# A change to a kernel

A Trainium2 kernel in raw Bass. Each change is traced through the code before it is run; then its result is given, and at the end why.

## The inputs

From the reference program:

~~~python
D_MODEL = 1024
BATCH = 1
SEQ = 256
DEPTH = 2
HEAD_DIM = 64
N_HEADS = D_MODEL // HEAD_DIM
SB_HEADS = N_HEADS // 4
DIL_HEADS = N_HEADS - SB_HEADS
DIL_PATTERNS = ((128, 1), (512, 4), (2048, 16))
DIL_GROUP_HEADS = DIL_HEADS // len(DIL_PATTERNS)
OUT_WIDTH = (SB_HEADS + DIL_GROUP_HEADS) * HEAD_DIM
BLOCK = 128
N_BUCKETS = 32
MAX_DISTANCE = 2048
D_FF = 2816
RWKV_HEAD = 64
RWKV_HEADS = D_MODEL // RWKV_HEAD
D_DECAY_LORA = 64
D_AAA_LORA = 64
D_GATE_LORA = 160
NORM_EPS = 1e-6
GN_EPS = 64e-5
NEG_INF = -1e30
N_EVEN = (DEPTH + 1) // 2
N_ODD = DEPTH // 2
D_PLE = 256
D_POOL = 512
D_CONV = D_MODEL - D_POOL
POOL_WINDOWS = (2, 4, 8, 16)
N_POOL_GROUPS = len(POOL_WINDOWS)
POOL_GROUP_DIM = D_POOL // N_POOL_GROUPS
CONV_WIDTH = 31
D_IN_PROJ = D_POOL + 2 * D_CONV
D_FF_DENSE = 2816
N_EXPERTS = 8
TOP_K = 2
D_FF_EXPERT = 3584
N_DENSE = (DEPTH + 1) // 2
N_MOE = DEPTH // 2
DEEPNORM_ALPHA = (2.0 * DEPTH) ** 0.25
DEEPNORM_BETA = (8.0 * DEPTH) ** -0.25
def setup_inputs(seed=0):
    out = dict(first_inputs(seed))
    for name, value in second_inputs(seed + 1).items():
        if name != "x":
            out[name + "_2"] = value
    return out
def setup_inputs(seed=0):
    import zlib
    import numpy as np
    out = dict(_drawn_inputs(seed))
    spreads = {}
    factors = {'attn_q_norm': 7.901,
     'attn_k_norm': 7.716,
     'rw_w1': 8.0,
     'rw_w2': 8.0,
     'rw_a2': 2.903,
     'rw_kk': 80.579,
     'rw_lnx_b': 8.0,
     'pool_scale_2': 23.347,
     'conv_b_2': 6.582,
     'conv_ln_g_2': 27.573,
     'conv_ln_b_2': 29.994}
    for name, (base, spread) in spreads.items():
        noise = np.random.default_rng([zlib.crc32(name.encode()), seed]).standard_normal(out[name].shape)
        drawn = base * np.exp(spread * noise) if base else spread * noise
        out[name] = __import__('jax').numpy.asarray(drawn.astype(out[name].dtype))
    for name, factor in factors.items():
        out[name] = (out[name] * factor).astype(out[name].dtype)
    return out
~~~

## The kernel

This version passes the check below. Parts that the changes do not touch are left out, as marked.

~~~python
from contextlib import ExitStack
import numpy as np
import concourse.bass as bass
from concourse import mybir
F32 = mybir.dt.float32
F32R = mybir.dt.float32r
ALU = mybir.AluOpType
ACT = mybir.ActivationFunctionType
AX_X = mybir.AxisListType.X
P = 128
D = 1024
T = 256
KT = D // P
TT = T // P
# ... lines 15 to 18 left out
UNIT = KT * CHUNK
HEAD = 64
# ... lines 21 to 33 left out
POOL_WINDOWS = (2, 4, 8, 16)
# ... lines 35 to 38 left out
RAW_SLOTS = 3
MORE_SLOTS = 2
MORE_RAW_AT = 9 * KT * T
AFTER_MIXES = {("rw_wo", 3): ("rw_wv", 3, 4), ("ffn_w_gate", 33): ("rw_wk", 3, 7), ("ffn_w_up", 33): ("rw_wr", 3, 8)}
# ... lines 43 to 68 left out
def constant_arrays():
    row, col = np.arange(P)[:, None], np.arange(P)[None, :]
    c = np.zeros((P, N_CONST), np.float32)
    def put(name, value):
        at = CONST_AT[name]
# ... lines 74 to 85 left out
    before = (row < col).astype(np.float32)
    stick = np.concatenate([before, np.ones((P, P), np.float32), before], axis=1)
    dil = []
    for tile in range(TT):
        keys = np.arange(P * (tile + 1))[None, :]
# ... lines 91 to 102 left out
    count = np.stack([1.0 / np.minimum(t + 1.0, w) for w in POOL_WINDOWS]).astype(np.float32)
    count = np.broadcast_to(count.reshape(1, -1), (P, 4 * T))
# ... lines 105 to 116 left out
    def several(name, first, n, split=True):
# ... lines 118 to 156 left out
class Track:
    def __init__(self, semaphore):
        self.semaphore, self.value, self.count, self.counted = semaphore, {}, 0, False
    def step(self, name):
        self.count += 1
        if self.counted:
            assert self.value[name] == self.count, (name, self.value[name], self.count)
        else:
            assert name not in self.value, name
            self.value[name] = self.count
        return self.semaphore, 1
    def at(self, name):
        return self.semaphore, self.value[name] if self.counted else 1
    def recount(self):
        self.count, self.counted = 0, True
class Uncounted:
# ... lines 173 to 175 left out
    scalar_tensor_tensor = tensor_copy = tensor_reduce = reciprocal = memset = wait_ge = then_inc = silent
# ... lines 177 to 183 left out
class Kernel:
    def __init__(self, nc, ctx, dram, out):
# ... lines 186 to 208 left out
        at = nc.sbuf_base
        self.xn = sb("normed_T", KT * T)
        other_hi = nc.alloc_sbuf_tensor_at("other_source_hi", [P, KT * T], F32R, offset=at)
        at = nc.sbuf_base
# ... lines 213 to 215 left out
        self.arena = sb("arena", ARENA)
# ... lines 217 to 221 left out
        self.std, self.rstd, self.mean = sb("std", T), sb("rstd", T), sb("mean", T)
        self.crowded = sb("crowded", 1, mybir.dt.int32)
        self.bank = [ctx.enter_context(nc.psum_tensor(f"bank{i}", [P, 512], F32)) for i in range(8)]
        more = [self.arena[:, MORE_RAW_AT + i * UNIT:MORE_RAW_AT + (i + 1) * UNIT] for i in range(MORE_SLOTS)]
# ... lines 226 to 243 left out
        self.rw_mm, self.rw_act, self.rw_dve = track("rwkv_lora_done"), track("rwkv_evicted"), track("rwkv_mixed")
# ... lines 245 to 249 left out
        self.pair_fin = [track(f"pair{i}_finished") for i in range(PAIRS)]
# ... lines 251 to 271 left out
    def place_units(self):
        first = min(n for n, (name, _, _) in enumerate(self.stream) if name.startswith("exp_"))
        self.first_wide = first
        turn = [RAW_SLOTS + i for i in range(MORE_SLOTS)] + [(first - len(AFTER_MIXES) + i) % RAW_SLOTS for i in range(RAW_SLOTS)]
        self.slot, self.landing, self.before = [], [], []
        held = [[] for _ in self.raw_slots]
        placed = 0
        for n, (name, i, _) in enumerate(self.stream):
# ... lines 280 to 297 left out
    def col(self, name, i=0):
        return self.param[:, PARAM_AT[name] + i:PARAM_AT[name] + i + 1]
    def con(self, name):
        at = CONST_AT[name]
        return self.const[:, at:at + dict(CONSTS)[name]]
# ... lines 303 to 307 left out
        at = slice((j % HALVES) * HALF, (j % HALVES + 1) * HALF)
# ... lines 309 to 319 left out
        before = [j for j, (m, _) in enumerate(k.halves) if m < n]
# ... lines 321 to 345 left out
def mm(k, dst, lhsT, rhs, start, stop, shared=False):
    return k.pe.matmul(dst, lhsT, rhs, start=start, stop=stop, skip_group_check=shared)
def mm3(k, dst, w, at, src, src_at, start, stop, shared, moving_weights=False):
    for i, (a, b) in enumerate(((0, 0), (0, 1), (1, 0))):
        lhsT, rhs = (src[b][:, src_at], w[a][:, at]) if moving_weights else (w[a][:, at], src[b][:, src_at])
        ins = mm(k, dst, lhsT, rhs, start and i == 0, stop and i == 2, shared)
# ... lines 352 to 369 left out
        ins = mm(k, k.bank[bank][:, 0:T], k.con("ones"), blk(k.sq, i), i == 0, i == n_k - 1)
    ins.then_inc(*k.norm_sums.step((f, "square")))
def root_scalar(k, f, bank, n, eps):
    k.act.wait_ge(*k.norm_sums.at((f, "square")))
    k.act.activation(k.std[:, :], k.bank[bank][:, 0:T], ACT.Sqrt, bias=k.con(eps),
                     scale=1.0 / n).then_inc(*k.norm_roots.step((f, "std")))
def root_vector(k, f):
    k.dve.wait_ge(*k.norm_roots.at((f, "std")))
    k.dve.reciprocal(k.rstd[:, :], k.std[:, :]).then_inc(*k.normed.step((f, "rstd")))
    k.dve.wait_ge(*k.normed.at((f, "rstd")))
# ... lines 380 to 387 left out
        ins = mm(k, k.bank[bank][:, 0:T], k.con("ones"), blk(z, i), i == 0, i == n_k - 1)
# ... lines 389 to 406 left out
def norm_to_x_scalar(k, f, z, gain, bias, layer):
    layer_norm_scalar(k, f, z, 4, KT)
    for i in range(KT):
        k.act.wait_ge(*k.normed.at((f, "scaled", i)))
        k.act.activation(blk(k.x, i), blk(z, i), ACT.Identity, bias=k.col(bias, layer * KT + i),
                         scale=1.0).then_inc(*k.x_normed.step((f, i)))
# ... lines 413 to 417 left out
def source_from_norm_scalar(k, fill, f, z, bias, layer, high):
    for i in range(KT):
        k.act.wait_ge(*k.normed.at((f, "scaled", i)))
        k.act.activation(high(i), blk(z, i), ACT.Identity, bias=k.col(bias, layer * KT + i),
                         scale=1.0).then_inc(*k.src_hi.step((fill, i)))
    for i in range(KT):
        k.act.activation(blk(k.x, i), blk(z, i), ACT.Identity, bias=k.col(bias, layer * KT + i),
                         scale=1.0).then_inc(*k.x_normed.step((f, i)))
# ... lines 426 to 449 left out
def ffn_tensor(k, f, tr, names, first, n, late=False):
    gate_name, up_name, down_name = names
    for i in range(n):
        banks = unit_banks(k, i)
        for part, name in ((0, gate_name), (1, up_name)):
            for s in range(2):
                j = k.half[name, first + i, s]
                k.pe.wait_ge(k.w_ready, j + 1)
                for b in range(2):
                    if s == 0 and i >= 2:
                        k.pe.wait_ge(*tr.hidden.at((f, i - 1, b, ("gate_sum", "bank")[part])))
                    if part == 1 and s == 0 and i == 1 and b == 1 and late:
                        k.pe.wait_ge(*k.norm_roots.at((f, "std")))
# ... lines 463 to 471 left out
        if late and i == 0:
            k.pe.wait_ge(k.consts_landed, 16)
            k.pe.wait_ge(*k.square_sum.at((f, 1)))
            mm(k, k.bank[7][:, 0:T], k.con("ones"), blk(k.sq, 0), True, True).then_inc(*k.norm_sums.step((f, "square")))
# ... lines 476 to 492 left out
def ffn_scalar(k, f, tr, names, first, n, late=False):
    gate_name, up_name, down_name = names
    def silus(i):
        for b in range(2):
            piece = blk(k.act_buf, 2 * (i % 2) + b)
            k.act.wait_ge(*tr.hidden.at((f, i, b, "gate" if late else "gate_sum")))
            k.act.activation(piece, piece, ACT.Silu).then_inc(*tr.gates.step((f, i, b, "silu")))
    def low(i, b, tile, part):
        bank = unit_banks(k, i)[b][part]
        k.act.copy(blk(tile, 2 * (i % 2) + b), bank[:, T:2 * T]).then_inc(*tr.gates.step((f, i, b, ("gate", "up")[part])))
# ... lines 503 to 527 left out
def ffn_vector(k, f, tr, names, first, n, late=False):
    gate_name, up_name, down_name = names
    def rooted(i, b, tile, before, name):
        j = 2 * (i % 2) + b
        k.dve.wait_ge(*tr.hidden.at((f, i, b, before)))
        k.dve.tensor_tensor(blk(tile, j), blk(tile, j), k.rstd[:, :], ALU.mult).then_inc(*tr.hidden.step((f, i, b, name)))
    def total(i, b, tile, part, name):
        piece = blk(tile, 2 * (i % 2) + b)
        k.dve.wait_ge(*tr.gates.at((f, i, b, ("gate", "up")[part])))
# ... lines 537 to 591 left out
def half_ffn_scalar(k, which, before):
    f = f"half{which}"
    for i in range(KT):
# ... lines 595 to 603 left out
        k.act.activation(blk(k.source[0], i), blk(k.x, i), ACT.Copy,
                         scale=k.col("ffn_norm", which * KT + i)).then_inc(*k.src_hi.step((f, i)))
# ... lines 606 to 633 left out
def project_tensor(k, name, i, bank, fill=None, tokens_first=False, between=None):
# ... lines 635 to 664 left out
        self.Q, self.K, self.V = k.arena[:, 0:A], k.arena[:, A:2 * A], k.arena[:, 2 * A:3 * A]
        at = 3 * A
        self.bias = k.arena[:, at:at + GROUP_HEADS * N_GROUPS * N_LOGIT]
# ... lines 668 to 676 left out
        self.slot = [self.work[:, 8 * T + i * cols:8 * T + (i + 1) * cols] for i in range(4)]
# ... lines 678 to 698 left out
def attention_tensor(k):
    a = AttentionTiles(k)
    for i in range(12):
# ... lines 702 to 714 left out
        for u in NORM_AFTER.get(i, ()):
            if u >= 5:
                k.pe.wait_ge(*k.at_act.at(("root", u - 2)))
# ... lines 718 to 747 left out
    at = slice((MERGED_AT + 2 * u + s) * T, (MERGED_AT + 2 * u + s + 1) * T)
    for c in blocks:
        ins = mm3(k, k.bank[OUT_BANKS[c // 2]][:, (c % 2) * T:(c % 2 + 1) * T], k.weights(j), slice(c * P, (c + 1) * P),
                  k.source, at, u == 0 and s == 0 and c % 2 == 0, u == 1 and s == 1, True)
# ... lines 752 to 756 left out
    bank = k.bank[SUMS_BANK]
# ... lines 758 to 760 left out
        ins = mm(k, bank[:, T + tt:T + tt + 1], k.sq[:, tt * P:(tt + 1) * P], k.con("ones")[:, 0:1], True, True)
    ins.then_inc(*k.norm_sums.step(("attn", "square")))
def stick_scores_tensor(k, a, h):
    rows, block, bank = slice(HEAD * (h % 2), HEAD * (h % 2) + HEAD), h // 2, k.bank[h]
# ... lines 765 to 771 left out
    bank, plus, between = k.bank[h], a.slot[h][:, N_LOGIT:2 * N_LOGIT], a.slot[h][:, 2 * N_LOGIT:3 * N_LOGIT]
# ... lines 773 to 779 left out
    rows, bank, wt = slice(HEAD * (h % 2), HEAD * (h % 2) + HEAD), k.bank[h], a.slot[h][:, 3 * N_LOGIT:4 * N_LOGIT]
# ... lines 781 to 826 left out
def attention_scalar(k):
# ... lines 828 to 833 left out
    k.act.mul(a.minus, k.con("ident"), -1.0).then_inc(*k.at_act.step("minus"))
    for i in range(12):
        split_hi(k, "attn_w_in", i, 0)
        if i == 3:
            for h in range(SB_HEADS):
                soft = a.slot[h][:, 0:N_LOGIT]
                k.act.wait_ge(*k.at_act.at(("exp", h)))
                k.act.activation(soft, soft, ACT.Ln, bias=k.con("one"), scale=1.0).then_inc(*k.at_act.step(("ln", h)))
# ... lines 842 to 848 left out
        bank = k.bank[unit_bank(i)]
# ... lines 850 to 864 left out
        if i == 2:
# ... lines 866 to 869 left out
            for h in range(SB_HEADS):
                soft = a.slot[h][:, 0:N_LOGIT]
                k.act.wait_ge(*k.at_act.at(("abs", h)))
                k.act.activation(soft, soft, ACT.Exp, scale=-1.0).then_inc(*k.at_act.step(("exp", h)))
# ... lines 874 to 878 left out
        for u in NORM_AFTER.get(i, ()):
            if u >= 5:
                k.act.wait_ge(*k.at_dve.at(("root", u - 2)))
            k.act.wait_ge(*k.at_mm.at(("head_sum", u)))
            k.act.activation(a.norm_tiles(u)[0], k.bank[6 + u % 2][:, :], ACT.Sqrt, scale=1.0 / HEAD)\
                .then_inc(*k.at_act.step(("root", u)))
# ... lines 885 to 923 left out
def attention_vector(k):
# ... lines 925 to 930 left out
    for i in range(12):
# ... lines 932 to 949 left out
        if i == 11:
            k.dve.wait_ge(*k.at_pool.at("bias"))
            dilated_logits_vector(k, a, 0)
        split_lo(k, "attn_w_in", i, 1)
        if i == 1:
            root_vector(k, "attn")
            k.dve.wait_ge(*k.norm_roots.at(("attn", "std_of_token")))
            k.dve.reciprocal(a.rstd_of_token, a.std_of_token).then_inc(*k.normed.step(("attn", "rstd_of_token")))
# ... lines 958 to 964 left out
        for u in NORM_AFTER.get(i, ()):
            s_s, s_r = a.norm_tiles(u)
            unit = a.unit(u)
            k.dve.wait_ge(*k.at_act.at(("root", u)))
            k.dve.reciprocal(s_r, s_s).then_inc(*k.at_dve.step(("root", u)))
            k.dve.wait_ge(*k.at_dve.at(("root", u)))
# ... lines 971 to 1010 left out
def dilated_share_vector(k, a, j):
    for tt in (1, 0):
# ... lines 1013 to 1015 left out
        k.dve.reciprocal(small[:, 3:4], small[:, 2:3]).then_inc(*k.at_dve.step(("inverse", j, tt)))
        k.dve.wait_ge(*k.at_dve.at(("inverse", j, tt)))
        k.dve.tensor_scalar(w4[:, 0:width], w4[:, 0:width], small[:, 3:4], None, ALU.mult)\
            .then_inc(*k.at_dve.step(("share", j, tt)))
def attention_gpsimd(k):
# ... lines 1021 to 1028 left out
        ins = k.pool.tensor_tensor(piece, piece, masked, ALU.add)
    ins.then_inc(*k.at_pool.step("bias"))
    squares_gpsimd(k, "attn")
    k.pool.wait_ge(*k.normed.at(("attn", "least_square")))
    for u in range(3, 9):
        square = head_square(k, u).rearrange("p (b t) -> p b t", b=2)
        least = a.least_square.rearrange("p (o t) -> p o t", o=1).to_broadcast([P, 2, T])
        k.pool.wait_ge(*k.at_act.at(("unit", u)))
        k.pool.tensor_tensor(square, square, least, ALU.add).then_inc(*k.at_pool.step(("squares", u)))
class RwkvTiles:
    def __init__(self, k):
        A = KT * T
        self.ld, self.r, self.kx, self.a = (k.arena[:, i * A:(i + 1) * A] for i in range(4))
        self.g = k.arena[:, 5 * A:6 * A]
        self.xx = self.bonus = k.arena[:, 6 * A:7 * A]
        self.VN = k.arena[:, 10 * A:11 * A]
        self.xm = {MIX_W: self.VN, MIX_A: self.g, MIX_K: k.arena[:, 7 * A:8 * A], MIX_G: self.VN,
                   MIX_R: k.arena[:, 8 * A:9 * A], MIX_V: k.arena[:, 4 * A:5 * A]}
        at = 9 * A
        self.lora = k.arena[:, at:at + 4 * T]
        at += 4 * T
        self.WC = k.arena[:, at:at + KT * T // RW_CHUNK]
        at += KT * T // RW_CHUNK
# ... lines 1052 to 1057 stand in the diff
        self.v = [k.act_buf[:, 2 * i * T:2 * (i + 1) * T] for i in range(2)]
        self.homes = [(w[:, 0:A], w[:, A:2 * A]) for w in (k.w_hi_scratch[:, :], k.w_lo_scratch[:, :])]
        self.ar = k.arena[:, 0:2 * A].rearrange("p (w x) -> p w x", w=2)
MIX_R, MIX_W, MIX_K, MIX_V, MIX_A, MIX_G = range(6)
PAIRS = 2
UNITS = KT // PAIRS
ROUNDS = 26
# ... lines 1065 to 1075 stand in the diff
def claim_bank(k, use):
    n = RW_USES.index(use)
    if n >= 4:
# ... lines 1079 to 1084 stand in the diff
            k.pe.wait_ge(*k.rw_act.at(earlier))
    return use_bank(k, use)
def unit_of(tile, u):
    return tile[:, 2 * u * T:(2 * u + 2) * T]
def steps(program, n):
    for _ in range(n):
        next(program)
        yield
def rwkv_project_tensor(k, t, use, name, u, which):
    w = k.raw_unit(name, u)
    k.pe.wait_ge(*k.landed(k.unit[name, u]))
    bank = claim_bank(k, (use, u))
    for j in range(2):
        for kt in range(KT):
# ... lines 1099 to 1105 left out
def key_norm_tensor(k, t, u):
    k.pe.wait_ge(*k.rw_pre_act.at(("squares", u)))
    bank = claim_bank(k, ("norm", u))
    for i in range(2 * TT):
        ins = mm(k, bank[:, 2 * i:2 * i + 2], t.kk2[:, i * P:(i + 1) * P], k.con("head_ones")[:, 0:P:HEAD], True, True)
    ins.then_inc(*k.rw_mm.step(("norm", u)))
def key_inverse_tensor(k, t, u):
    k.pe.wait_ge(*k.rw_pre_dve.at(("inverse", u)))
    bank = claim_bank(k, ("inv", u))
    for i in range(2 * TT):
        ins = mm(k, bank[:, i * P:(i + 1) * P], t.tmp[:, i * P:(i + 1) * P], k.con("ident"), True, True)
    ins.then_inc(*k.rw_mm.step(("inv", u)))
def bonus_tensor(k, t, u):
    k.pe.wait_ge(*k.rw_pre_dve.at(("rk", u)))
    bank = claim_bank(k, ("bonus", u))
# ... lines 1121 to 1126 stand in the diff
    for j in range(2):
        for s in range(TT):
            ins = k.pe.transpose(bank[:, (2 * j + s) * P:(2 * j + s + 1) * P],
                                 blk(t.v[u % 2], j)[:, s * P:(s + 1) * P], k.con("ident"))
    ins.then_inc(*k.rw_mm.step(("turn", u)))
def gate_out_tensor(k, t):
# ... lines 1133 to 1135 left out
    for c in range(0, KT, 2):
        bank = claim_bank(k, ("gate", c // 2))
        for j in range(2):
            for i in range(2):
                ins = mm(k, bank[:, j * T:(j + 1) * T], w[:, i * D + (c + j) * P:i * D + (c + j + 1) * P],
                         t.lora[:, (2 + i) * T:(3 + i) * T], i == 0, i == 1)
                if i == 1 and j == 1:
                    ins.then_inc(*(k.raw_taken.step(("gate_out", 0)) if c == KT - 2 else k.rw_mm.step(("gate", c // 2))))
                yield
def wo_tensor(k, t, u, blocks):
    w = k.raw_unit("rw_wo", u)
    if 0 in blocks:
        k.pe.wait_ge(*k.landed(k.unit["rw_wo", u]))
        claim_bank(k, ("wo", u))
    for kt in blocks:
        k.pe.wait_ge(*k.pair_fin[kt % PAIRS].at((kt, "out")))
        for j in range(2):
            ins = mm(k, use_bank(k, ("wo", u))[:, j * T:(j + 1) * T], w[:, kt * CHUNK + j * P:kt * CHUNK + (j + 1) * P],
                     blk(t.r, kt), kt == 0 and j == 0, kt == KT - 1, True)
            if kt == KT - 1 and j == 1:
                ins.then_inc(*k.raw_taken.step(("rw_wo", u)))
            yield
def dense_tensor(k, t, p):
    u = p + 1
    if u < UNITS:
        keys = rwkv_project_tensor(k, t, "K", "rw_wk", u, MIX_K)
        yield from steps(keys, 4)
    bonus_tensor(k, t, p)
    yield
# ... lines 1165 to 1170 stand in the diff
        rate = rwkv_project_tensor(k, t, "R", "rw_wr", u, MIX_R)
        yield from steps(rate, KT)
        key_norm_tensor(k, t, u)
        yield
        yield from rate
        key_inverse_tensor(k, t, u)
# ... lines 1177 to 1183 stand in the diff
    squares_tensor(k, "rwkv", 4, KT)
    k.pe.wait_ge(*k.norm_roots.at(("rwkv", "std")))
    w_in, w_out = k.raw_unit("lora_in", 0, P, 2 * KT * HEAD), k.raw_unit("lora_out", 0, HEAD, 2 * D)
    k.pe.wait_ge(*k.landed(k.unit["lora_in", 0]))
    for i, which in enumerate((MIX_W, MIX_A)):
        for kt in range(KT):
            k.pe.wait_ge(*k.rw_dve.at((which, kt)))
            ins = mm(k, use_bank(k, ("lora", i))[0:HEAD, 0:T], w_in[:, (i * KT + kt) * HEAD:(i * KT + kt + 1) * HEAD],
                     blk(t.xm[which], kt), kt == 0, kt == KT - 1)
        ins.then_inc(*(k.rw_mm.step(("lora", 0)) if i == 0 else k.raw_taken.step(("lora_in", 0))))
    for _ in rwkv_project_tensor(k, t, "K", "rw_wk", 0, MIX_K):
        pass
    k.pe.wait_ge(*k.landed(k.unit["lora_out", 0]))
    for i in range(2):
        k.pe.wait_ge(*k.rw_act.at(("lora", i)))
        for c in range(0, KT, 2):
            n = 4 * i + c // 2
            bank = claim_bank(k, ("out", n))
            for j in range(2):
                ins = mm(k, bank[:, j * T:(j + 1) * T], w_out[:, i * D + (c + j) * P:i * D + (c + j + 1) * P],
                         t.lora[0:HEAD, i * T:(i + 1) * T], True, True)
            ins.then_inc(*(k.raw_taken.step(("lora_out", 0)) if n == 7 else k.rw_mm.step(("out", n))))
    for _ in rwkv_project_tensor(k, t, "gate_in", "gate_in", 0, MIX_G):
        pass
    key_norm_tensor(k, t, 0)
    for _ in rwkv_project_tensor(k, t, "R", "rw_wr", 0, MIX_R):
        pass
    values = rwkv_project_tensor(k, t, "V", "rw_wv", 0, MIX_V)
    for _ in steps(values, KT):
        pass
    key_inverse_tensor(k, t, 0)
    for _ in values:
        pass
    for p in range(UNITS):
        pairs = [pair_tensor(k, t, PAIRS * p + i, i) for i in range(PAIRS)]
        dense = dense_tensor(k, t, p)
# ... lines 1220 to 1231 stand in the diff
    k.act.wait_ge(*k.raw_taken.at(("rw_wv", u)))
    k.act.copy(t.v[u % 2], use_bank(k, ("V", u))[:, :]).then_inc(*k.rw_act.step(("V", u)))
def turned_scalar(k, t, u):
    k.act.wait_ge(*k.rw_mm.at(("turn", u)))
    k.act.copy(unit_of(t.VN, u), use_bank(k, ("turn", u))[:, :]).then_inc(*k.rw_act.step(("turn", u)))
def keys_scalar(k, t, u):
    k.act.wait_ge(*k.raw_taken.at(("rw_wk", u)))
    k.act.copy(unit_of(t.kx, u), use_bank(k, ("K", u))[:, :]).then_inc(*k.rw_act.step(("K", u)))
# ... lines 1240 to 1242 left out
def key_root_scalar(k, t, u):
    k.act.wait_ge(*k.rw_mm.at(("norm", u)))
    k.act.activation(t.root, use_bank(k, ("norm", u))[:, 0:8], ACT.Sqrt).then_inc(*k.rw_act.step(("norm", u)))
def rate_scalar(k, t, u):
    k.act.wait_ge(*k.raw_taken.at(("rw_wr", u)))
    k.act.copy(unit_of(t.r, u), use_bank(k, ("R", u))[:, :]).then_inc(*k.rw_act.step(("R", u)))
def gate_scalar(k, t, c):
    k.act.wait_ge(*(k.raw_taken.at(("gate_out", 0)) if c == 3 else k.rw_mm.at(("gate", c))))
    k.act.copy(unit_of(t.g, c), use_bank(k, ("gate", c))[:, :]).then_inc(*k.rw_act.step(("gate", c)))
def rwkv_scalar(k):
# ... lines 1253 to 1256 left out
    for i, func in enumerate((ACT.Tanh, ACT.Copy)):
        k.act.wait_ge(*(k.rw_mm.at(("lora", 0)) if i == 0 else k.raw_taken.at(("lora_in", 0))))
# ... lines 1259 to 1261 left out
    for i, (dst, offset) in enumerate(((t.ld, "rw_w0"), (t.a, "rw_a0"))):
        for c in range(0, KT, 2):
            n = 4 * i + c // 2
            k.act.wait_ge(*(k.raw_taken.at(("lora_out", 0)) if n == 7 else k.rw_mm.at(("out", n))))
            for j in range(2):
                ins = k.act.activation(blk(dst, c + j), use_bank(k, ("out", n))[:, j * T:(j + 1) * T], ACT.Sigmoid,
                                       bias=k.col(offset, c + j), scale=1.0)
# ... lines 1269 to 1276 left out
        k.act.activation(unit_of(t.grow, u), unit_of(t.cum, u), ACT.Exp, scale=DECAY_SCALE)
        k.act.activation(unit_of(t.ld, u), unit_of(t.ld, u), ACT.Exp, scale=DECAY_SCALE)
        k.act.activation(unit_of(t.cum, u), unit_of(t.cum, u), ACT.Exp, scale=-DECAY_SCALE)\
# ... lines 1280 to 1302 left out
    for i in range(PAIRS):
        k.act.wait_ge(*k.pair_fin[i].at((KT - PAIRS + i, "out")))
    split_hi(k, "rw_wo", 3)
def key_unit_vector(k, t, u):
    dve, ve = k.dve, k.rw_pre_dve
    dve.wait_ge(*k.rw_act.at(("K", u)))
    for j in range(2):
        ins = dve.tensor_scalar(blk(t.kk, j), blk(t.kx, 2 * u + j), k.col("rw_kk", 2 * u + j), None, ALU.mult)
# ... lines 1311 to 1314 left out
        ins = dve.tensor_scalar(blk(t.tmp, j), blk(t.a, 2 * u + j), -1.0, k.col("rw_ka", 2 * u + j), ALU.add, ALU.mult)
# ... lines 1316 to 1318 left out
def key_inverse_vector(k, t, u):
    dve, ve = k.dve, k.rw_pre_dve
    dve.wait_ge(*k.rw_act.at(("norm", u)))
    dve.tensor_scalar(t.inverse, t.root, 1e-12, None, ALU.max).then_inc(*ve.step(("most", u)))
    dve.wait_ge(*ve.at(("most", u)))
    dve.reciprocal(t.inverse, t.inverse).then_inc(*ve.step(("one_over", u)))
    dve.wait_ge(*ve.at(("one_over", u)))
    spread = t.inverse.rearrange("p (h o) -> p h o", o=1).to_broadcast([P, 8, HEAD])
    dve.tensor_copy(t.tmp.rearrange("p (h c) -> p h c", h=8), spread).then_inc(*ve.step(("inverse", u)))
def key_scaled_vector(k, t, u):
    dve, ve = k.dve, k.rw_pre_dve
    dve.wait_ge(*k.rw_mm.at(("inv", u)))
    dve.tensor_tensor(t.kk, t.kk, use_bank(k, ("inv", u))[:, :], ALU.mult).then_inc(*ve.step(("unit", u)))
# ... lines 1332 to 1348 left out
        ins = dve.scalar_tensor_tensor(blk(t.tmp, j), blk(t.r, c), k.col("rw_rk", c), blk(t.kx, c), ALU.mult, ALU.mult)
# ... lines 1350 to 1356 left out
def bonus_vector(k, t, u):
    k.dve.wait_ge(*k.rw_mm.at(("bonus", u)))
    k.dve.wait_ge(*k.rw_act.at(("V", u)))
    k.dve.tensor_tensor(unit_of(t.bonus, u), use_bank(k, ("bonus", u))[:, :], t.v[u % 2], ALU.mult)\
        .then_inc(*k.rw_pre_dve.step(("bonus", u)))
PREPARED_AT = {9: key_unit_vector, 10: key_rate_vector, 15: key_inverse_vector, 19: key_scaled_vector, 20: decayed_vector,
               21: rate_key_vector, 22: rate_grown_vector, 23: key_shrunk_vector}
def rwkv_vector(k):
# ... lines 1365 to 1374 left out
        for kt in range(KT):
# ... lines 1376 to 1380 left out
    dve.wait_ge(*k.rw_mm.at(("lora", 0)))
# ... lines 1382 to 1386 left out
    for u in range(UNITS):
        dve.wait_ge(*k.rw_act.at(("out", u)))
        for c in (2 * u, 2 * u + 1):
            ins = dve.tensor_tensor_scan(blk(t.cum, c), k.con("restart"), blk(t.ld, c), 0.0, ALU.mult, ALU.add)
# ... lines 1391 to 1393 left out
            .then_inc(*ve.step(("before", u)))
    dve.wait_ge(*k.rw_act.at(("out", 7)))
    key_rate_vector(k, t, 0)
    for step in (key_inverse_vector, key_scaled_vector, decayed_vector, rate_key_vector, rate_grown_vector, key_shrunk_vector):
        step(k, t, 0)
    dve.wait_ge(k.rw_masks_landed, 16)
# ... lines 1400 to 1406 stand in the diff
                bonus_vector(k, t, p)
            if n in PREPARED_AT and u < UNITS:
                PREPARED_AT[n](k, t, u)
    split_lo(k, "rw_wo", 3)
    for v in range(4):
        dve.wait_ge(*k.raw_taken.at(("rw_wo", v)))
        for j in range(2):
            c = 2 * v + j
            dve.tensor_tensor(blk(k.x, c), blk(k.x, c), use_bank(k, ("wo", v))[:, j * T:(j + 1) * T], ALU.add)\
# ... lines 1416 to 1423 left out
    for kt in range(0, KT, PAIRS):
# ... lines 1425 to 1434 left out
def dense(z, size):
# ... lines 1436 to 1438 left out
class PairTiles:
    def __init__(self, k, t, kt, slot):
        first, second = t.homes[slot]
        self.sc_cols = first[:, 0:4 * N_MAT * C]
        self.sc = self.sc_cols.rearrange("p (m i w t) -> p m i w t", i=2, m=N_MAT, w=2)
        self.MabT, self.MrbT = self.sc[:, :, 0, 0, :], self.sc[:, :, 0, 1, :]
        self.MakT, self.MrkT = self.sc[:, :, 1, 0, :], self.sc[:, :, 1, 1, :]
        at = 4 * N_MAT * C
        self.Ti, self.TiT, self.U = (first[:, at + i * N_MAT * C:at + (i + 1) * N_MAT * C] for i in range(3))
        self.lev = [second[:, i * N_MAT * C:(i + 1) * N_MAT * C] for i in range(2)]
        self.KH, self.BH, self.Xs, self.y, self.y2 = (second[:, (2 + i) * T:(3 + i) * T] for i in range(5))
        self.VN = blk(t.VN, kt)
        self.X = [k.sq[:, (slot * 4 + i) * N_MAT * C:(slot * 4 + i + 1) * N_MAT * C] for i in range(4)]
        self.X.append(k.hidden_scratch[:, slot * N_MAT * C:(slot + 1) * N_MAT * C])
        self.S = [t.states[:, (slot * 4 + i) * HEAD:(slot * 4 + i + 1) * HEAD] for i in range(4)]
        self.b = k.bank[2 * slot], k.bank[2 * slot + 1]
        self.bt, self.kt_ = blk(t.a, kt), blk(t.kx, kt)
        self.WC = t.WC[:, kt * 4:(kt + 1) * 4]
        self.ar = t.ar[:, :, kt * T:(kt + 1) * T]
        self.masks, self.kt = t.masks, kt
    def mask(self, i, n=1):
        return self.masks[:, i * C:(i + n) * C].rearrange("p (o t) -> p o t", o=1).to_broadcast([P, N_MAT, n * C])
# ... lines 1461 to 1466 left out
def pair_tensor(k, t, kt, slot):
    z = PairTiles(k, t, kt, slot)
    pe, p, a, d, g = k.pe, k.pair_mm[slot], k.pair_act[slot], k.pair_dve[slot], k.pair_pool[slot]
    b0, b1 = z.b
    head_ones, ident = k.con("head_ones"), k.con("ident")
    if kt >= PAIRS:
        pe.wait_ge(*a.at((kt - PAIRS, "std")))
    pe.wait_ge(*k.rw_pre_dve.at(("ops", kt // PAIRS)))
# ... lines 1475 to 1494 left out
    for li, size in enumerate(LEVELS):
# ... lines 1496 to 1504 left out
        if li == 1:
            pe.wait_ge(*k.rw_act.at(("turn", kt // PAIRS)))
# ... lines 1507 to 1532 left out
    for n in range(4):
        s, c = divmod(n, 2)
        if n > 0:
# ... lines 1536 to 1539 left out
            ins.then_inc(*p.step((kt, "keys", n)))
# ... lines 1541 to 1556 left out
        if n < 3:
            for h in range(2):
                m = 2 * s + h
                mm(k, b0[part(h), 0:HEAD], mat(z.KH, c, m), mat(z.VN, c, m), True, False)
                ins = mm(k, b0[part(h), 0:HEAD], mat(z.BH, c, m), mat(z.U, c, m), False, True)
# ... lines 1562 to 1564 left out
    for s in range(TT):
        for c, h in QUADRANTS:
            m = 2 * s + h
            mm(k, z.b[c][part(h), s * C:(s + 1) * C], mat(z.U, c, m), z.MrbT[part(c), 2 * h + s, :], True, False)
            ins = mm(k, z.b[c][part(h), s * C:(s + 1) * C], mat(z.VN, c, m), z.MrkT[part(c), 2 * h + s, :], False, True)
    ins.then_inc(*p.step((kt, "y")))
    yield
    pe.wait_ge(*d.at((kt, "y")))
# ... lines 1573 to 1579 stand in the diff
    act, p, a, d = k.act, k.pair_mm[slot], k.pair_act[slot], k.pair_dve[slot]
    b0, b1 = z.b
    yield
    yield
    if kt < PAIRS:
        act.wait_ge(*k.rw_zeroed.at("zeros"))
    for li, size in enumerate(LEVELS):
        act.wait_ge(*p.at((kt, "x", li)))
        act.copy(half_columns(z.X[li], size, 0), dense(b0[:, 0:N_MAT * C // 2], size)).then_inc(*a.step((kt, "X", li)))
# ... lines 1589 to 1594 left out
    for n in range(4):
# ... lines 1596 to 1601 left out
        if n == 0:
            act.wait_ge(*p.at((kt, "S", 1)))
            act.copy(z.S[1], b0[:, 0:HEAD]).then_inc(*a.step((kt, "S", 1)))
        if n == 3:
            act.wait_ge(*p.at((kt, "y_states")))
            act.copy(z.y, b0[:, 0:T]).then_inc(*a.step((kt, "y")))
        yield
    yield
    act.wait_ge(*d.at((kt, "centred")))
# ... lines 1611 to 1617 stand in the diff
    dve, p, a, d, g = k.dve, k.pair_mm[slot], k.pair_act[slot], k.pair_dve[slot], k.pair_pool[slot]
    b0, b1 = z.b
    def chained(ins, name):
        ins.then_inc(*d.step((kt, name)))
        dve.wait_ge(*d.at((kt, name)))
    for h in range(2):
# ... lines 1624 to 1631 left out
        for to, at, mask in ((z.Ti, 0, 8), (z.TiT, P, 2)):
# ... lines 1633 to 1638 left out
    earlier = finish_vector(k, t, kt - PAIRS, slot) if kt >= PAIRS else None
    for li, size in enumerate(LEVELS):
# ... lines 1641 to 1649 left out
        dve.tensor_tensor(piece, piece, dense(b1[:, 0:N_MAT * C // 2], size), ALU.add).then_inc(*d.step((kt, "tt", li)))
# ... lines 1651 to 1655 left out
    for n in range(4):
        s, c = divmod(n, 2)
        if n > 0:
            if n == 1:
                dve.wait_ge(*a.at((kt, "Xs")))
            dve.wait_ge(*p.at((kt, "keys", n)))
# ... lines 1662 to 1667 left out
        if n in (1, 2):
            dve.wait_ge(*p.at((kt, "S", n + 1)))
            dve.wait_ge(*(a.at((kt, "S", 1)) if n == 1 else d.at((kt, "S", n))))
            dve.scalar_tensor_tensor(z.S[n + 1], z.S[n], z.WC[:, n:n + 1], b0[:, 0:HEAD], ALU.mult, ALU.add)\
# ... lines 1672 to 1675 left out
    for c in range(2):
        piece = z.y.rearrange("p (s c t) -> p s c t", s=TT, c=2)[:, :, c, :]
        ins = dve.tensor_tensor(piece, z.b[c][:, 0:P].rearrange("p (s t) -> p s t", s=TT), piece, ALU.add)
# ... lines 1679 to 1681 left out
    chained(dve.scalar_tensor_tensor(z.y, b0[:, 0:T], -1.0 / HEAD, z.y, ALU.mult, ALU.add), "centred")
    yield
    if kt >= KT - PAIRS:
        yield from finish_vector(k, t, kt, slot)
def finish_vector(k, t, kt, slot):
# ... lines 1687 to 1696 stand in the diff
    dve.scalar_tensor_tensor(z.y, z.y, k.col("rw_lnx_b", kt), blk(t.bonus, kt), ALU.add, ALU.add)\
        .then_inc(*d.step((kt, "y_bonus")))
    yield
    dve.wait_ge(*d.at((kt, "y_bonus")))
    dve.wait_ge(*k.rw_act.at(("gate", 3)))
    dve.tensor_tensor(blk(t.r, kt), z.y, blk(t.g, kt), ALU.mult).then_inc(*d.step((kt, "out")))
def pair_gpsimd(k, t, kt, slot):
    z = PairTiles(k, t, kt, slot)
# ... lines 1705 to 1707 left out
    def hat(src, name):
        src3 = src.rearrange("p (c t) -> p c t", t=C)
        wc = z.WC.rearrange("p (c o) -> p c o", o=1).to_broadcast([P, T // C, C])
# ... lines 1711 to 1726 left out
    at = ARENA - 4 * TE_TAPS * P
# ... lines 1728 to 1731 left out
        ins = k.pool.tensor_scalar(tap_matrix(k, i), k.con("ident"), k.col("conv_w_2", (layer * CONV_WIDTH + j) * 4 + g),
                                   None, ALU.mult)
# ... lines 1734 to 1736 left out
        at = 0
# ... lines 1738 to 1777 left out
        ins = mm(k, k.bank[g][:, 0:T], w[:, g * P:(g + 1) * P], t.dd[:, g, :], True, True)
# ... lines 1779 to 1809 left out
    j, kt = k.half["w_out_2", 4 * layer + v, s], 2 * v + s
# ... lines 1811 to 1813 left out
        ins = mm3(k, k.bank[c // 2][:, (c % 2) * T:(c % 2 + 1) * T], k.weights(j), slice(c * P, (c + 1) * P),
                  k.source, slice(kt * T, (kt + 1) * T), kt == 0 and c % 2 == 0, kt == KT - 1, True)
# ... lines 1816 to 1826 left out
        bank, two = k.bank[4 + q % 4], slice(2 * (u % 2) * T, 2 * (u % 2) * T + 2 * T)
# ... lines 1828 to 1850 left out
        k.act.activation(blk(t.y, g), blk(t.y, g), ACT.Silu, bias=k.col("conv_ln_b_2", layer * 4 + g), scale=1.0)\
# ... lines 1852 to 1881 left out
    for _ in range(n):
# ... lines 1883 to 1968 left out
        ins = k.pool.tensor_tensor(t.dd[:, i, :], t.sums[i][:, i, PAD_POOL:UP], t.inv[:, i, :], ALU.mult)
# ... lines 1970 to 1987 left out
def per_layer_scalar(k, layer, ready):
    pT, gate, _ = per_layer_tiles(k)
# ... lines 1990 to 2003 left out
def per_layer_vector(k, layer):
    pT, gate, prod = per_layer_tiles(k)
# ... lines 2006 to 2029 left out
        self.logits, self.order, self.first, self.second = (small[:, i * TT * E:(i + 1) * TT * E] for i in range(4))
# ... lines 2031 to 2034 left out
        self.earlier, self.ramp = k.arena[:, 6 * A:6 * A + P], k.arena[:, 6 * A + P:6 * A + 2 * P]
# ... lines 2036 to 2050 left out
    at = PARAM_AT["router_w_2"]
    for kt in range(KT):
        k.pe.wait_ge(*k.x_normed.at((("ln1", 1), kt)))
        ins = mm(k, k.bank[4][0:E, 0:T], k.param[:, at + kt * E:at + (kt + 1) * E], blk(k.x, kt), kt == 0, kt == KT - 1)
# ... lines 2055 to 2058 left out
        ins = mm(k, k.bank[5][:, tt * E:(tt + 1) * E], t.gT[:, tt * P:(tt + 1) * P], k.con("ident")[0:E, 0:E], True, True)
# ... lines 2060 to 2072 left out
def route_scalar(k):
# ... lines 2074 to 2076 left out
    k.act.dma_start(k.arena[:, 6 * A:6 * A + 2 * P], k.dram["moe_tables"]).then_inc(k.moe_landed, 16)
# ... lines 2078 to 2251 left out
class OwnBanks:
# ... lines 2253 to 2256 left out
    def next(self, emptied_by):
        k = self.k
        if len(self.emptied) >= 2:
            k.pe.wait_ge(*self.emptied[-2])
        self.emptied.append(emptied_by)
        return k.bank[6 + len(self.emptied) % 2]
# ... lines 2263 to 2344 left out
def own_tensor(k):
    t = MoeTiles(k)
    mt, sc, ve = k.own_mm, k.own_act, k.own_dve
    ident = k.con("ident")
# ... lines 2349 to 2365 left out
    def turn(n):
# ... lines 2367 to 2415 left out
def own_scalar(k):
# ... lines 2417 to 2419 left out
    def turn(n, spare):
# ... lines 2421 to 2426 left out
    def down(n):
        e, i = divmod(n, EXPERT_UNITS)
        split_both(split_hi, k, EXPERT_DOWN, n)
        if i == EXPERT_UNITS - 1:
# ... lines 2431 to 2434 left out
            for c in range(2):
                k.act.activation(t.y_own[e % 2][0][:, c * 512:(c + 1) * 512], k.bank[2 * (e % 2) + c][:, :], ACT.Copy,
                                 scale=t.own_gate[e % 4]).then_inc(*sc.step(("y", e, c)))
# ... lines 2438 to 2456 left out
def own_vector(k):
# ... lines 2458 to 2460 left out
    def turn(n, spare):
# ... lines 2462 to 2510 left out
def tensor_program(k):
# ... lines 2512 to 2521 left out
    ln_to_x_tensor(k, ("ln2", 0), dense_z(k), lambda c: k.pe.wait_ge(*k.ffn.hidden.at(("dense", "z", c))))
# ... lines 2523 to 2537 left out
def scalar_program(k):
# ... lines 2539 to 2568 left out
    k.act.wait_ge(k.out_written, 16 * 2 * TT)
# ... lines 2570 to 2693 left out
~~~

## The check

Each version is built for the chip and then run in the instruction-level simulator with its race detector on. The run must end, and the outputs must be finite and agree with the reference within bounds. A version can fail by a data race, a semaphore race, a deadlock, NaN or inf, wrong values, a read of memory that it has not written, or a refusal by the build. The simulator fills memory that was never written with NaN and refuses most reads of bytes that still belong to an earlier tile.

## Change 1, to the kernel above

~~~diff
--- before.py
+++ after.py
@@ -1052,6 +1052,8 @@
         self.states = k.arena[:, at:at + PAIRS * 4 * HEAD]
         at += PAIRS * 4 * HEAD
         self.root, self.inverse = k.arena[:, at:at + 8], k.arena[:, at + 8:at + 16]
+        at += 16
+        self.group = [[k.arena[:, at + 8 * i + 4 * j:at + 8 * i + 4 * (j + 1)] for j in range(2)] for i in range(PAIRS)]
         self.masks = k.arena[:, ARENA - N_RW_MASK * RW_CHUNK:ARENA]
         self.tmp, self.kk, self.kk2 = (k.xn[:, 2 * i * T:2 * (i + 1) * T] for i in range(3))
         self.grow, self.cum = k.source_scratch[0][:, :], k.source_scratch[1][:, :]
@@ -1065,11 +1067,13 @@
 RW_USES = [("lora", 0), ("lora", 1), ("K", 0)] + [("out", i) for i in range(8)] + [("gate_in", 0), ("norm", 0), ("R", 0),
                                                                                 ("V", 0), ("inv", 0)]
 for _u in range(1, UNITS):
-    RW_USES += [("K", _u), ("bonus", _u - 1), ("turn", _u - 1)] + [("gate", _c) for _c in range(4) if _u == 1]
+    RW_USES += [("K", _u), ("bonus", _u - 1), ("turn", _u - 1)]
+    RW_USES += [("gate", _c) for _c in range(4)] if _u == 1 else [("spread", _u - 2)]
     RW_USES += [("R", _u), ("norm", _u), ("inv", _u), ("V", _u)]
-RW_USES += [("bonus", UNITS - 1), ("turn", UNITS - 1)] + [("wo", _u) for _u in range(4)]
+RW_USES += [("bonus", UNITS - 1), ("turn", UNITS - 1), ("spread", UNITS - 2)] + [("wo", _u) for _u in range(4)]
 DENSE_STEPS = [4, 5] + [2, 1] * 5 + [2] * 10 + [3, 3, 2]
 LAST_STEPS = [2, 2] + [2, 1] * 5 + [1] * 10 + [2, 2, 1]
+SPREAD_AFTER, SPREAD_ROUND, LAST_SPREAD_AFTER = 12, 5, 7
 GATE_ROUNDS = (8, 9, 10, 11)
 def use_bank(k, use):
     return k.bank[4 + RW_USES.index(use) % 4]
@@ -1079,6 +1083,8 @@
         earlier = RW_USES[n - 4]
         if earlier[0] == "inv":
             k.pe.wait_ge(*k.rw_pre_dve.at(("unit", earlier[1])))
+        elif earlier[0] == "spread":
+            k.pe.wait_ge(*k.pair_fin[PAIRS - 1].at((PAIRS * earlier[1] + PAIRS - 1, "y_scaled")))
         elif earlier[0] == "bonus":
             k.pe.wait_ge(*k.rw_pre_dve.at(earlier))
         else:
@@ -1121,6 +1127,19 @@
     for j in range(2):
         ins = mm(k, bank[:, j * T:(j + 1) * T], k.con("head_ones"), blk(t.tmp, j), True, True)
     ins.then_inc(*k.rw_mm.step(("bonus", u)))
+def spread_bank(k, p, slot):
+    if p == UNITS - 1:
+        return k.bank[2 * slot + 1][:, 0:T]
+    return use_bank(k, ("spread", p))[:, slot * T:(slot + 1) * T]
+def spread_tensor(k, t, p):
+    if p < UNITS - 1:
+        claim_bank(k, ("spread", p))
+    for i in range(PAIRS):
+        z = PairTiles(k, t, PAIRS * p + i, i)
+        k.pe.wait_ge(*k.pair_fin[i].at((z.kt, "spread")))
+        for s in range(TT):
+            ins = mm(k, spread_bank(k, p, i)[:, s * P:(s + 1) * P], z.y2[:, s * P:(s + 1) * P], k.con("ident"), True, True)
+    ins.then_inc(*k.rw_mm.step(("spread", p)))
 def turn_values_tensor(k, t, u):
     bank = claim_bank(k, ("turn", u))
     k.pe.wait_ge(*k.rw_act.at(("V", u)))
@@ -1165,6 +1184,10 @@
     turn_values_tensor(k, t, p)
     yield
     if u < UNITS:
+        if p > 0:
+            yield from steps(keys, SPREAD_AFTER - 4)
+            spread_tensor(k, t, p - 1)
+            yield
         yield from keys
         if p == 0:
             yield from gate_out_tensor(k, t)
@@ -1177,7 +1200,12 @@
         yield
         yield from rwkv_project_tensor(k, t, "V", "rw_wv", u, MIX_V)
     else:
-        for v in range(4):
+        first = wo_tensor(k, t, 0, range(0, KT - 2 * PAIRS))
+        yield from steps(first, LAST_SPREAD_AFTER)
+        spread_tensor(k, t, p - 1)
+        yield
+        yield from first
+        for v in range(1, 4):
             yield from wo_tensor(k, t, v, range(0, KT - 2 * PAIRS))
 def rwkv_tensor(k):
     t = RwkvTiles(k)
@@ -1220,12 +1248,16 @@
         for n, count in enumerate(DENSE_STEPS if p < UNITS - 1 else LAST_STEPS):
             for pair in pairs:
                 next(pair)
-            for _ in range(count + (4 if p == 0 and n in GATE_ROUNDS else 0)):
-                next(dense, None)
+            more = (4 if n in GATE_ROUNDS else 0) if p == 0 else (1 if n == SPREAD_ROUND else 0)
+            for _ in range(count + more):
+                next(dense)
+        assert next(dense, None) is None
     for blocks in (range(KT - 2 * PAIRS, KT - PAIRS), range(KT - PAIRS, KT)):
         for v in range(4):
             for _ in wo_tensor(k, t, v, blocks):
                 pass
+            if v == 0 and KT - 1 not in blocks:
+                spread_tensor(k, t, UNITS - 1)
 def values_scalar(k, t, u):
     if u >= 2:
         k.act.wait_ge(*k.rw_pre_dve.at(("bonus", u - 2)))
@@ -1400,7 +1432,7 @@
     for p in range(UNITS):
         u = p + 1
         pairs = [pair_vector(k, t, PAIRS * p + i, i) for i in range(PAIRS)]
-        for n in range(ROUNDS + 4):
+        for n in range(ROUNDS + 6):
             for pair in pairs:
                 next(pair, None)
             if n == 4:
@@ -1573,7 +1605,9 @@
     mm(k, b0[:, 0:T], head_ones, z.y, True, True).then_inc(*p.step((kt, "sum")))
     yield
     pe.wait_ge(*a.at((kt, "y2")))
-    mm(k, b0[:, 0:T], head_ones, z.y2, True, True).then_inc(*p.step((kt, "sum2")))
+    for s in range(TT):
+        ins = mm(k, b0[:, 2 * s:2 * s + 2], z.y2[:, s * P:(s + 1) * P], head_ones[:, 0:P:HEAD], True, True)
+    ins.then_inc(*p.step((kt, "sum2")))
     yield
 def pair_scalar(k, t, kt, slot):
     z = PairTiles(k, t, kt, slot)
@@ -1611,7 +1645,8 @@
     act.activation(z.y2, z.y, ACT.Square).then_inc(*a.step((kt, "y2")))
     yield
     act.wait_ge(*p.at((kt, "sum2")))
-    act.activation(z.y2, b0[:, 0:T], ACT.Sqrt, bias=k.con("eps_gn"), scale=1.0 / HEAD).then_inc(*a.step((kt, "std")))
+    act.activation(t.group[slot][0], b0[:, 0:4], ACT.Sqrt, bias=k.con("eps_gn"), scale=1.0 / HEAD)\
+        .then_inc(*a.step((kt, "std")))
     yield
 def pair_vector(k, t, kt, slot):
     z = PairTiles(k, t, kt, slot)
@@ -1687,10 +1722,16 @@
     z = PairTiles(k, t, kt, slot)
     dve, a, d = k.dve, k.pair_act[slot], k.pair_fin[slot]
     dve.wait_ge(*a.at((kt, "std")))
-    dve.reciprocal(z.y2, z.y2).then_inc(*d.step((kt, "rstd")))
+    root, inverse = t.group[slot]
+    dve.reciprocal(inverse, root).then_inc(*d.step((kt, "rstd")))
+    dve.wait_ge(*d.at((kt, "rstd")))
+    dve.tensor_copy(z.y2.rearrange("p (h c) -> p h c", h=4),
+                    inverse.rearrange("p (h o) -> p h o", o=1).to_broadcast([P, 4, HEAD])).then_inc(*d.step((kt, "spread")))
     yield
-    dve.wait_ge(*d.at((kt, "rstd")))
-    dve.scalar_tensor_tensor(z.y, z.y, k.col("rw_lnx_g", kt), z.y2, ALU.mult, ALU.mult).then_inc(*d.step((kt, "y_scaled")))
+    yield
+    dve.wait_ge(*k.rw_mm.at(("spread", kt // PAIRS)))
+    dve.scalar_tensor_tensor(z.y, z.y, k.col("rw_lnx_g", kt), spread_bank(k, kt // PAIRS, slot), ALU.mult, ALU.mult)\
+        .then_inc(*d.step((kt, "y_scaled")))
     yield
     dve.wait_ge(*d.at((kt, "y_scaled")))
     dve.wait_ge(*k.rw_pre_dve.at(("bonus", kt // PAIRS)))
~~~

### Trace

1. Hunks in order.
- RwkvTiles: `self.group`, two [P, 4] pieces per slot, follows `root`/`inverse` in the arena.
- `RW_USES`: adds ("spread", 0), ("spread", 1) and ("spread", 2), so banks 4 to 7 rotate differently. New constants follow.
- `claim_bank`: a successor of a spread waits for `y_scaled` of slot 1.
- New `spread_bank` and `spread_tensor`.
- `dense_tensor`: a spread inside the keys (p > 0) and inside the first `wo` unit (p = 3).
- `rwkv_tensor`: one extra step at round 5, strict `next`, an assert, and a final spread after v = 0.
- `rwkv_vector`: ROUNDS + 6.
- `pair_tensor`/`pair_scalar`: `sum2` becomes token-major [128, 4], and its root goes to `group`.
- `finish_vector`: reciprocal on [P, 4], a broadcast copy into `y2`, two yields, then a PSUM operand.

2. Space. WC ends at 9·2048 + 1024 + 32 = 19488, taking chunk 64. States add 512 and root/inverse 16. The group takes 16 more and ends at 20032, if the lines left out add nothing. VN starts at 10·2048 = 20480, so they do not meet. `MORE_RAW_AT` = 18432 does cover this range, but it covers `lora` and `states` too. In `place_units` the turn that includes those slots is tied to `first_wide`, the `exp_` stream. The placing lines are left out; `group` has the same exposure as its neighbours.

3. Arithmetic. `z.y2[:, s*P:(s+1)*P]` is stationary with K = channels and M = 128 tokens, and the rhs is the two head columns. Columns 2s and 2s+1 of b0 hold the sum per token and head. Both matmuls use start and write disjoint columns. The second start clears bits, not data, as the Trainium skill's PSUM page states. ACT reads b0[:, 0:4], all four columns written on 128 partitions. The copy puts inverse[token, 2s+h] at column (2s+h)·64+c = s·128+h·64+c. Multiplying with `ident` turns it to [channel, token] at columns s·128 onward. That is the old `rstd` value, head for head.

4. Operands. DVE's `scalar_tensor_tensor` reads one PSUM tensor, and `z.y` with the column gain is in SBUF. Only one PSUM tensor input is present, so it is legal. `y2` already was an operand beside `head_ones`, so its dtype suits an F32 matmul with `ident`. ACT writes only SBUF.

5. Does `y2` suffer an overwrite? ACT Square writes it, PE `sum2` reads it, ACT waits for `sum2` before `std`, and DVE waits for `std` before the copy. PE waits for (kt, "spread") on both slots. The next Square, for kt+2, waits for `centred`, which DVE issues after its wait on rw_mm ("spread", ...). The order is complete. The DVE read of `inverse` after its reciprocal is covered by the wait on `rstd`.

6. Uses by index. 0 to 26 are unchanged (K1 16, bonus0 17, turn0 18, gates 19-22, R1 23, norm1 24, inv1 25, V1 26). Then K2 27, bonus1 28, turn1 29, spread0 30, R2 31, norm2 32, inv2 33, V2 34. Then K3 35, bonus2 36, turn2 37, spread1 38, R3 39, norm3 40, inv3 41, V3 42. Then bonus3 43, turn3 44, spread2 45, wo 46-49. For p = 1 and 2 the claims in `dense_tensor` follow that order: K at the first step, bonus, turn, spread in mid keys, R, norm, inv, V.

7. Predecessors. spread0 waits for V1 evicted, which `turn_values_tensor(1)` already required. spread1 likewise needs V2. spread2 needs unit 3 from DVE round 19 of p = 2. V2 waits for `y_scaled` of kt 1, V3 of kt 3, wo3 of kt 5. Slot 1 is issued after slot 0 on DVE, and that queue is FIFO, so both halves are read. wo0 follows V3, wo1 bonus3, wo2 turn3.

8. R2 now follows K2; can PE wait too early for that eviction? For p = 1 and 2 the running totals are 4, 9, 11, 12, 14, 16, 18, 19. Keys take 4+2+8+1+4 = 19 steps, so R is claimed as step 20, in round 8. The ACT schedule is left out. For p = 0 keys end at step 18 in round 7, and round 8 gives 2+4 steps. gate1 (index 20) follows K1 (16) and is claimed as the fifth of those. The passing code therefore already waits in round 8 for K1's eviction, and the p = 1 and 2 wait has the same round. No cycle arises if the ACT rounds do not differ by p.

9. Step counts. DENSE_STEPS sums to 9+15+20+8 = 52. p = 0: 16+2+16 gates+16+1+1+16 = 68 = 52+16. p = 1, 2: 16+2+1+16+1+1+16 = 53 = 52+1. p = 3: 2+8+1+24 = 35, and LAST_STEPS 4+15+10+5 = 34, plus 1. The strict `next` never runs dry and the assert holds.

10. Spread timing. In p = 1 the spread is step 15, reached in round 5 (14 after round 4). In p = 3 it is step 10, with 9 after round 4, again round 5. PE waits there for DVE's copy, in the first section of `earlier`. The lines that advance `earlier` are left out. At one advance per level of two rounds, section 1 is in round 2 or 3 and the third, with the wait, is in 6 or 7, after PE's round 5. Five advances are needed. X has five entries and the steps hold `[2, 1] * 5`, which fits. Two advances per level would put the wait in round 4, a possible deadlock; the two blank yields point to the slower pace.

11. Last group. `finish_vector` runs from `yield from`, interleaved over slots. Both copies are issued before either wait on ("spread", 3). PE first needs `out` of 4 and 5, issued earlier on DVE, then runs v = 0 and the spread. wo blocks 6 and 7 come later. One more yield is needed and the range grew by two.

12. Last banks are 1 and 3. Their earlier reader is DVE's `y` addition, which PE waited for before `sum`. The wo accumulations stay in 6, 7, 4, 5, so no start clears them; spread2 in bank 5 is read before wo3 claims it.

13. Do later programs meet the rotated wo banks? The late ffn's bank 7 waits for `square_sum` part 1. The unit bank map is left out; full x for unit 0 requires all wo reads before unit 1. This part rests partly on unseen lines.

14. Semaphores. `pair_fin` is stepped only by DVE and rw_mm only by PE, each in one order, and every name is new per kt or p. No mixed increments are found.

15. Weighing. No fault was found. The riskiest access is DVE's read of the spread bank, closed by `dve.wait_ge(*k.rw_mm.at(("spread", kt // PAIRS)))` and the `y_scaled` branch of `claim_bank`. The remaining risk is a deadlock from the unseen pace of `earlier`. The forecast is a pass.

Verdict before the run: it passes the check (chance of passing: 85 in 100).

### Result

The version passed the check.

## Why change 1 passed

A near version failed with a data race:

~~~text
PsumBankConflict: PSUM bank conflict (core 0): DVE READ(bank6) and the earlier PE WRITE(bank6) both use PSUM bank 6, partitions 0-31, and nothing orders them: the earlier instruction is PE instruction #5314 and engine DVE is only synchronized with PE instructions through #5312.
Prior Instruction I-6097 :  PE Matmult out=[dt.float32@bank6_set+384:[[512, 128], [1, 128]]] in=[dt.float32@consts_set:[[780, 128], [1, 128]], dt.float32@weights_lo_scratch_50_set+3712:[[4096, 128], [1, 128]]] start_tensor_calc=True stop_tensor_calc=True tile_size=(128, 128) tile_position=(0, 0)  update:S[rwkv_lora_done]++1
[cut]
~~~

From that version to this one:

~~~diff
--- before.py
+++ after.py
@@ -1074,5 +1074,5 @@
 DENSE_STEPS = [4, 5] + [2, 1] * 5 + [2] * 10 + [3, 3, 2]
 LAST_STEPS = [2, 2] + [2, 1] * 5 + [1] * 10 + [2, 2, 1]
-SPREAD_AFTER, SPREAD_ROUND = 12, 5
+SPREAD_AFTER, SPREAD_ROUND, LAST_SPREAD_AFTER = 12, 5, 7
 GATE_ROUNDS = (8, 9, 10, 11)
 def use_bank(k, use):
@@ -1140,5 +1140,5 @@
         for s in range(TT):
             ins = mm(k, spread_bank(k, p, i)[:, s * P:(s + 1) * P], z.y2[:, s * P:(s + 1) * P], k.con("ident"), True, True)
-        ins.then_inc(*k.rw_mm.step(("spread", p, i)))
+    ins.then_inc(*k.rw_mm.step(("spread", p)))
 def turn_values_tensor(k, t, u):
     bank = claim_bank(k, ("turn", u))
@@ -1202,5 +1202,5 @@
     else:
         first = wo_tensor(k, t, 0, range(0, KT - 2 * PAIRS))
-        yield from steps(first, 7)
+        yield from steps(first, LAST_SPREAD_AFTER)
         spread_tensor(k, t, p - 1)
         yield
@@ -1730,5 +1730,5 @@
     yield
     yield
-    dve.wait_ge(*k.rw_mm.at(("spread", kt // PAIRS, slot)))
+    dve.wait_ge(*k.rw_mm.at(("spread", kt // PAIRS)))
     dve.scalar_tensor_tensor(z.y, z.y, k.col("rw_lnx_g", kt), spread_bank(k, kt // PAIRS, slot), ALU.mult, ALU.mult)\
         .then_inc(*d.step((kt, "y_scaled")))
~~~

The easiest place to break is the bank shared by both slots. For p = 0 and p = 1, `spread_bank` gives each slot half of one bank. `RW_USES` puts these spreads at 30 and 38, so both are in bank 6; spread 2 is at 45, in bank 5.

In the near version each slot had its own increment inside the loop. DVE, waiting on slot 0's, could read columns 0 to 255 while PE still wrote slot 1's half. The message shows this: the write is `bank6_set+384`, which is slot 1, s = 1 (256 + 128). Its operand offset 3712 is slot 1's `z.y2` (2048 + 1536 + 128). DVE was synchronized only through #5312, likely slot 0's last matmul, and the write is #5314.

Here `ins.then_inc(*k.rw_mm.step(("spread", p)))` stands after the loop over slots, and both DVE reads wait for it, so no PE write to the bank is open. The later claim waits for slot 1's `y_scaled`, the second read in DVE order.

The deciding rule is in the message and in the Trainium skill's PSUM page: two engines must be ordered by bank and quadrant, even at disjoint columns. The page measures a `PSUM_COLLISION` for TensorE writes overlapping VectorE reads; the near version on a chip: not run.

The trace in hindsight. The forecast was right. Steps 5 and 7 ordered the copies, the matmuls and the bank's next claim, and step 15 named the read of the spread bank with its wait. None said that slot 0's read shares a bank with slot 1's matmuls, or that one increment after both slots is what orders them; that risk was not tested. The counts 68, 53 and 35 and the spread's round 5 recompute. Steps 2, 8, 10 and 13 leaned on left-out lines, and step 10 guessed the pace of `earlier`. The pass settles that no deadlock or race comes from that pace or from the rotated `wo` banks.

To carry over. When a change lets two producers fill halves of one PSUM bank in the same quadrants, check that the reader of the first half waits for the last matmul into the whole bank, not only for the one that fills its own columns, or that the matmuls into the other half wait for that reader.
